# A change to a kernel

A Trainium2 kernel in raw Bass for eight cores. Each change is traced through the code before it is run; then its result is given, and at the end why.

## The inputs

From the reference program:

~~~python
D_MODEL = 2048
BATCH = 4
SEQ = 2048
DEPTH = 1
DEC_BATCH = 128
DEC_SEQ = 4
PAST_LEN = 16384
PAGE_SIZE = 128
POOL_WINDOWS = (2, 4, 8, 16)
N_POOL_GROUPS = len(POOL_WINDOWS)
D_POOL = D_MODEL // 2
POOL_GROUP = D_POOL // N_POOL_GROUPS
POOL_BUF = max(POOL_WINDOWS) - 1
N_HEADS = 4
HEAD_QK = D_MODEL // (2 * N_HEADS)
HEAD_V = D_MODEL // N_HEADS
MLSTM_CHUNK = 64
D_FF = ((8 * D_MODEL // 3 + 255) // 256) * 256
PLE_DIM = 256
EPS = 1e-6
kernel_name = 'hybrid_pool_mlstm_decoder_step'
def setup_inputs(seed: int = 0) -> dict:
    key = jax.random.key(seed)
    ks = jax.random.split(key, 32)
    def nrm(k, shape, scale=1.0):
        return jax.random.normal(k, shape, jnp.float32) * scale
    H, K, V = N_HEADS, HEAD_QK, HEAD_V
    n_in = D_POOL + 2 * H * K + 2 * H * V + 2 * H + 2 * D_MODEL
    return {
        'x_prompt': nrm(ks[0], (BATCH, SEQ, D_MODEL)),
        'x_sample': nrm(ks[1], (DEC_BATCH, DEC_SEQ, D_MODEL)),
        'p_prompt': nrm(ks[2], (DEPTH, BATCH, SEQ, PLE_DIM)),
        'p_sample': nrm(ks[3], (DEPTH, DEC_BATCH, DEC_SEQ, PLE_DIM)),
        'state_pool': nrm(ks[4], (DEPTH, DEC_BATCH, POOL_BUF, D_POOL)),
        'state_C': nrm(ks[5], (DEPTH, DEC_BATCH, H, K, V), 0.5),
        'state_n': nrm(ks[6], (DEPTH, DEC_BATCH, H, K), 0.5),
        'state_m': nrm(ks[7], (DEPTH, DEC_BATCH, H)),
        'g_pre_mix': 1.0 + nrm(ks[8], (DEPTH, D_MODEL), 0.05),
        'w_in': nrm(ks[9], (DEPTH, D_MODEL, n_in), D_MODEL ** -0.5),
        'b_i': nrm(ks[10], (DEPTH, H), 0.1),
        'b_f': jnp.linspace(3.0, 6.0, H, dtype=jnp.float32)[None, :] + nrm(ks[11], (DEPTH, H), 0.1),
        'w_pool_grp': nrm(ks[12], (DEPTH, N_POOL_GROUPS, POOL_GROUP, POOL_GROUP), POOL_GROUP ** -0.5),
        's_pool': 1.0 + nrm(ks[13], (DEPTH, D_POOL), 0.1),
        'g_head': 1.0 + nrm(ks[14], (DEPTH, H, V), 0.05),
        'w_pa': nrm(ks[15], (DEPTH, D_POOL, D_MODEL), D_POOL ** -0.5),
        'w_pb': nrm(ks[16], (DEPTH, H * V, D_MODEL), (H * V) ** -0.5),
        'w_out': nrm(ks[17], (DEPTH, D_MODEL, D_MODEL), D_MODEL ** -0.5),
        'g_post_mix': 1.0 + nrm(ks[18], (DEPTH, D_MODEL), 0.05),
        'g_pre_ffn': 1.0 + nrm(ks[19], (DEPTH, D_MODEL), 0.05),
        'w_gate': nrm(ks[20], (DEPTH, D_MODEL, D_FF), D_MODEL ** -0.5),
        'w_up': nrm(ks[21], (DEPTH, D_MODEL, D_FF), D_MODEL ** -0.5),
        'w_down': nrm(ks[22], (DEPTH, D_FF, D_MODEL), D_FF ** -0.5),
        'g_post_ffn': 1.0 + nrm(ks[23], (DEPTH, D_MODEL), 0.05),
        'w_ple': nrm(ks[24], (DEPTH, PLE_DIM, D_MODEL), PLE_DIM ** -0.5),
        'w_ple_gate': nrm(ks[25], (DEPTH, D_MODEL, D_MODEL), D_MODEL ** -0.5),
    }
~~~

## The kernel

This version passes the check below. Parts that the changes do not touch are left out, as marked.

~~~python
import concourse.bass as bass
import concourse.mybir as mybir
import contextlib
import numpy as np
from concourse.bass_utils import run_bass_kernel_spmd
F32 = mybir.dt.float32
BF16 = mybir.dt.bfloat16
ALU = mybir.AluOpType
AF = mybir.ActivationFunctionType
AX = mybir.AxisListType
DM = 2048
NPFX = 1024
# ... lines 13 to 34 left out
    def up(self, name, *event, by=1):
        self.n[name] = self.n.get(name, 0) + by
        self.value_of[(name, *event)] = self.n[name]
        return self.sem(name), by
    def landed(self, name, *event):
        return self.up(name, *event, by=16)
    def at(self, name, *event):
        return self.sem(name), self.value_of.get((name, *event), 1)
# ... lines 43 to 71 left out
class Pace:
    def __init__(self, gen, rate):
        self.gen, self.rate, self.acc = gen, rate, 0.0
    def tick(self):
        self.acc += self.rate
        while self.acc >= 1.0:
            self.acc -= 1.0
            next(self.gen, None)
    def rest(self):
        for _ in self.gen:
            pass
def flat(t):
    return t.rearrange("p a b -> p (a b)")
# ... lines 85 to 142 left out
        L.ps = ps
        L.x = din("x", [NPFX + T, DM])
        L.xT_in = din("xT", [48, 128, 368])
        L.pT_in = din("pT", [3, 128, 736])
        L.posh = din("posh", [1, HALO])
        L.spoolT = din("spoolT", [4, 128, 2 * NSEQ * 20])
        L.sC = din("sC", [NSEQ, 4, 256, 512])
        L.snT = din("snT", [4, 128, 32])
        L.smT = din("smT", [1, 64])
        L.smP = din("smP", [4, NSEQ])
        L.cst = din("cst", [128, NCONST])
        L.ghT_in = din("ghT", [128, 16])
        L.g_head = din("g_head", [1, 2048])
        L.wig_t = din("wig_t", [128, 128])
        L.wk_t = din("wk_t", [4, 128, 4096])
        L.wq_t = din("wq_t", [8, 128, 2048])
        L.wv_t = din("wv_t", [16, 128, 2048])
        L.wo_t = din("wo_t", [4, 128, 8192])
        L.wu_t = din("wu_t", [8, 128, 2048])
        L.wpool_t = din("wpool_t", [128, 2048])
        L.wmg_t = din("wmg_t", [16, 128, 7168])
        L.wout_t = din("wout_t", [16, 128, 2048])
        L.wgu_t = din("wgu_t", [44, 128, 4096])
        L.wdn_t = din("wdn_t", [16, 128, 5632])
        L.wpg_t = din("wpg_t", [16, 128, 2304])
        L.y_out = dout("y", [48, 128, 368])
        L.poolP = dout("poolP", [128, 120])
        L.CP = dout("CP", [4, 256, 512])
        L.nP = dout("nP", [128, 8])
        L.mP = dout("mP", [1, 4])
        L.poolS = dout("poolS", [4, 128, 480])
        L.CS = dout("CS", [NSEQ, 4, 256, 512])
        L.nS = dout("nS", [4, 128, 32])
        L.mS = dout("mS", [4, NSEQ])
        L.x1s = nc.dram_tensor("x1s", [3, 128, 16 * 368], F32).ap()
        L.fsc = nc.dram_tensor("fsc", [128, DN_KEPT * 368], F32).ap()
        A = L.A = Arena(big, SBUF_BYTES)
        B = Bump(A, 0, SBUF_BYTES)
        L.csb = B.alloc([128, NCONST], F32)
# ... lines 182 to 185 left out
        L.identF, L.tri, L.triS, L.onesS = take(128), take(128), take(64, 64), take(64, 64)
        L.selE, L.selT = take(17, 64), take(64, 16)
        L.gT, L.spT, L.bibc, L.bfbc = take(16), take(8), take(4), take(4)
        L.g1T, L.g2T, L.g3T = take(16), take(16), take(16)
        L.sel = L.selE[:, 0:16]
        L.identB = B.alloc([128, 128], BF16)
        L.onesF = B.alloc([128, 128], F32)
        L.onesB = B.alloc([128, 128], BF16)
        L.ghT = B.alloc([128, 16], F32)
        L.kts = B.alloc([64, 4, 256], BF16)
        L.vts2 = B.alloc([128, 4, 512], BF16)
        L.vts = L.vts2[0:64]
        L.mhalf = B.alloc([128, 1], F32)
        L.gst = B.alloc([128, 17, 16], F32)
        L.dmbS = B.alloc([64, 4], F32)
        L.bLS = B.alloc([64, 4], F32)
        L.mxrow = B.alloc([1, 64], F32)
        L.bLrow = B.alloc([1, 64], F32)
        L.mrun = B.alloc([1, 4], F32)
        L.emf = B.alloc([128, 4], F32)
        L.scr = B.alloc([128, 96], F32)
        L.ssz = B.alloc([128, 64], F32)
        L.wg = B.alloc([128, 16, 8], BF16)
        L.nZ = B.alloc([128, 4, 2], F32)
        L.emR = B.alloc([128, 64], F32)
        L.decR = B.alloc([128, 64], F32)
        L.dec_t = B.alloc([4, 64], F32)
        L.wkS = B.alloc([64, 4], F32)
        L.mnew_sm = B.alloc([16, 4], F32)
        L.mprevT = B.alloc([4, 16], F32)
        L.BD = B.alloc([4, 4, 16], F32)
        L.icnt = B.alloc([128, 4, HALO], F32)
        L.hT = B.alloc([128, 16, HALO + T], BF16)
        o_R1 = L.o_R1 = B.p
        L.bmT = B.alloc([128, 16, T], BF16)
        L.HnM = A.view(o_R1 + 1536, [128, 16, 8, 128], BF16)
        o_R3 = B.p
        L.kT = B.alloc([128, 8, T], BF16)
        L.aT = L.kT
        o_R2 = B.p
        L.wo_ = [B.alloc([128, 16, 512], BF16) for _ in range(2)]
        L.wkq = [A.view(o_R2 + i * 8192, [128, 16, 256], BF16) for i in range(4)]
        o_R4 = B.p
        L.qT = B.alloc([128, 2, 2, T], BF16)
        L.vtok = B.alloc([128, 9, 1024], BF16)
# ... lines 231 to 235 left out
        L.xbuf = [xst[XBUF[i]] for i in range(17)]
        PB = Bump(A, o_R5, o_END)
        L.hTP = PB.alloc([128, 16, NPFX], BF16)
        L.kP = PB.alloc([128, 8, 1024], BF16)
        L.xbf = [A.view(o_R3 + i * 4096, [128, DM], BF16) for i in range(2)]
        L.xjk = A.view(o_R3 + 8192, [128, DM], BF16)
        L.gbuf = A.view(o_R4 + 24576, [128, 9, 32], F32)
        L.pgst = A.view(o_R4 + 24576 + 1152, [128, 8, 4], F32)
        L.psT = [ps[:, i * 1024:(i + 1) * 1024].bitcast(BF16).rearrange("p (a b) -> p a b", a=16) for i in range(2)]
        LB = Bump(A, o_R5, o_END)
        L.Zst = LB.alloc([128, 2, 1024], F32)
        L.Zbf = LB.alloc([128, 2, 1024], BF16)
        L.nbf = LB.alloc([128, 2, 2], BF16)
        o_samp = LB.p
        L.Cb = [LB.alloc([128, 2, 2, 512], BF16) for _ in range(3)]
        L.qe = [LB.alloc([128, 2, 64], BF16) for _ in range(2)]
        L.qn = [LB.alloc([128, 2, 64], F32) for _ in range(2)]
        L.sgo_s = [LB.alloc([128, 4, 64], F32) for _ in range(2)]
        L.Sp_s = [LB.alloc([64, 64], BF16) for _ in range(2)]
        L.ebR = [LB.alloc([128, 64], F32) for _ in range(2)]
        L.ebD = LB.alloc([64, 64], F32)
        L.wkm = LB.alloc([64, 16], F32)
        L.wkmb = [LB.alloc([64, 16], BF16) for _ in range(2)]
        L.nsT = [LB.alloc([128, 2, 16], F32) for _ in range(2)]
        L.hN = LB.alloc([128, 4, 64], F32)
        L.hQ = LB.alloc([128, 4, 64], F32)
        L.dnR = LB.alloc([128, 64], F32)
        L.rsR = LB.alloc([128, 64], F32)
        o_samp_end = LB.p
        L.so = [LB.alloc([128, 512], F32) for _ in range(2)]
        L.bmb = [LB.alloc([128, 512], BF16) for _ in range(3)]
        L.Sp = [LB.alloc([128, 128], BF16) for _ in range(3)]
# ... lines 268 to 355 left out
    def bank(L, i, n=512):
        return L.ps[:, i * 512: i * 512 + n]
# ... lines 358 to 363 left out
def pe_program(pe, L, S):
# ... lines 365 to 431 left out
    def sample_scalars():
# ... lines 433 to 446 left out
        pe.matmul(tps[:, 432:496], L.onesF[0:4, :], flat(L.BD), start=True, stop=True).then_inc(*up("gate_pe", 16, "dec"))
# ... lines 448 to 482 left out
    ins.then_inc(*up("front_pe", "nZ"))
# ... lines 484 to 490 left out
    for j in range(24):
# ... lines 492 to 495 left out
        if j == 3:
            pe.wait_ge(*at("front_dve", "nZ"))
# ... lines 498 to 507 left out
    def sample_prep(h):
# ... lines 509 to 515 left out
        elif h == 2:
            pe.wait_ge(*at("sample_dve", 1, "rs"))
        else:
            pe.wait_ge(*at("sample_dve", h - 1, "Sp"))
            pe.wait_ge(*at("sample_dve", h - 1, "ebR"))
# ... lines 521 to 529 left out
        pe.wait_ge(*at("sample_dve", h, "ebD"))
# ... lines 531 to 536 left out
    def sample_units(v):
        h, s2 = v // 8, v % 8
        pe.wait_ge(*at("Cb%d" % (v % 3), v))
        if v % 8 == 0:
            pe.wait_ge(*at("sample_dve", h, "qn"))
            if h % 2 == 0:
                pe.wait_ge(*at("sample_dve", h + 1, "qn"))
                pe.wait_ge(*at("sample_act", h + 1, "kts"))
            else:
                pe.wait_ge(*at("sample_dve", h - 1, "rs"))
# ... lines 547 to 553 left out
    def sample_fin(h):
# ... lines 555 to 568 left out
        pe.wait_ge(*at("sample_dve", h, "n new"))
# ... lines 570 to 641 left out
    def to_features(pair, i):
        bps = bank(3)[:, 256:512].bitcast(BF16).rearrange("p (a b) -> p a b", b=128)
        pe.wait_ge(*at("step_dve", pair, "bm", i))
        pe.wait_ge(*at("step_dve", pair, "nZ", min(i + 1, 15)))
        if i >= 1:
            pe.wait_ge(*at("step_act", pair, "bmT", i - 1))
        for e4 in range(4):
            ins = pe.transpose(bps[:, e4, :], L.bmb[i % 3][:, e4 * 128:(e4 + 1) * 128], L.identB)
        ins.then_inc(*up("step_pe", pair, "bmT", i))
    def prompt(pair, side):
# ... lines 652 to 654 left out
        def scores(i):
            tt, hp = STEPS[i]
            h, t0 = pair * 2 + hp, tt * 128
            if i >= 1:
                pe.wait_ge(*at("step_dve", pair, "kw", i - 1))
# ... lines 660 to 677 left out
        def chunk(i):
# ... lines 679 to 682 left out
            pe.wait_ge(*at("step_dve", pair, "nbf", i - 2 if i >= 2 else -1))
            pe.wait_ge(*at("step_dve", pair, "Sp", i))
            pe.wait_ge(*at("step_dve", pair, "kw", i))
            if i >= 1:
                pe.wait_ge(*at("step_dve", pair, "nZ", i - 1))
            if i >= 2:
                pe.wait_ge(*at("step_act", pair, "bmT", i - 2))
            for dc in range(2):
                pe.matmul(D, L.qT[:, hp, dc, t0:t0 + 128], L.nbf[:, hp, dc:dc + 1], start=dc == 0, stop=False)
            pe.matmul(D, L.Sp[i % 3], L.onesB[:, 0:1], start=False, stop=True)
            for dc in range(2):
                ins = pe.matmul(un[:, dc:dc + 1], L.kw[i % 3][:, dc * 128:(dc + 1) * 128], L.onesB[:, 0:1], start=True, stop=True)
            ins.then_inc(*up("step_pe", pair, "den", i))
            pe.wait_ge(*at("step_act", pair, "Zbf", i - 2 if i >= 2 else -1))
            if i >= 1:
                pe.wait_ge(*at("step_dve", pair, "bm", i - 1))
            for dc in range(2):
                pe.matmul(N, L.qT[:, hp, dc, t0:t0 + 128], L.Zbf[:, hp, dc * 512:(dc + 1) * 512], start=dc == 0, stop=False)
            pe.matmul(N, L.Sp[i % 3], v, start=False, stop=True).then_inc(*up("step_pe", pair, "num", i))
            if i >= 1:
                pe.wait_ge(*at("step_dve", pair, "Z", i - 1))
            for dc in range(2):
                ins = pe.matmul(bank(5 + dc), L.kw[i % 3][:, dc * 128:(dc + 1) * 128], v, start=True, stop=True)
# ... lines 706 to 709 left out
        for i in range(16):
# ... lines 711 to 719 left out
            side.tick()
# ... lines 721 to 735 left out
    nu = 0
    def free_u(nu):
        if nu < 2:
            pe.wait_ge(*at("step_act", 1, "so", 14 + nu))
        elif nu == 2:
            pe.wait_ge(*at("step_dve", 1, "bm", 15))
        elif nu == 3:
            pe.wait_ge(*at("step_act", 1, "bmT", 15))
        elif nu >= 4:
            pe.wait_ge(*at("pool_act", "bank", nu - 4))
    def mix(g, banks, nu):
        for c in (2 * g, 2 * g + 1):
            for t0, n in CH:
                if g:
                    free_u(nu)
                elif nu >= 4:
                    pe.wait_ge(*at("pool_act", "mix 0", nu - 4))
                b_ = bank(banks[nu % 4], n)
# ... lines 754 to 758 left out
                ins.then_inc(*up("pool_pe", "bank" if g else "mix 0", nu))
                nu += 1
        return nu
    side.rate = 0.6
    for k, c in enumerate(U_ORDER):
        pe.wait_ge(*at(U_IN[k % 5], "u", k))
        for t0 in (0, 368, 736):
            free_u(nu)
            for kc in range(16):
                ins = pe.matmul(bank(ub[nu % 4], 368), L.wur[k % 5][:, kc, :], L.hT[:, kc, t0:t0 + 368],
                                start=kc == 0, stop=kc == 15)
            ins.then_inc(*up("pool_pe", "bank", nu))
            if nu == 1:
                to_features(1, 15)
            nu += 1
            side.tick()
        if c % 2 == 1 and k >= 3:
            if k == 3:
                pe.wait_ge(*at("wpl"))
            nu = mix(c // 2 + 1, ub, nu)
    side.rest()
    it = 0
    for c in range(16):
        w = L.wmg[c % 2]
# ... lines 783 to 797 stand in the diff
                ins = pe.matmul(pgb, w[:, 16 + kc, :], L.hT[:, kc, HALO + t0:HALO + t0 + n], start=kc == 0, stop=kc == 15)
            ins.then_inc(*up("merge_pe", "gb", it))
            if it == 0:
                mix(0, (4, 5, 6, 7), 0)
            if it >= 2:
                pe.wait_ge(*at("merge_dve", "ya", it - 2))
            for kc in range(16):
                ins = pe.matmul(pyb, w[:, 40 + kc, :], L.bmT[:, kc, t0:t0 + n], start=kc == 0, stop=kc == 15)
            ins.then_inc(*up("merge_pe", "yb", it))
            if it == 0:
                pe.wait_ge(*at("pool_act", "mix 0", 5))
            for kc in range(8):
                ins = pe.matmul(pya, w[:, 32 + kc, :], L.aT[:, kc, t0:t0 + n], start=kc == 0, stop=kc == 7)
            ins.then_inc(*up("merge_pe", "ya", it))
# ... lines 812 to 818 left out
    def norm2(c, pb):
        column_sums(c, "acc2", L.acc2[:, 0, 0:CH[c][1]], pb)
    for c in range(3):
        t0, n = CH[c]
        for q in range(8):
            m = c * 8 + q
            bb = (0, 2, 6)[m % 3]
            if q == 1 and c > 1:
                norm2(c - 2, 5)
            if q == 0:
# ... lines 829 to 836 stand in the diff
            for j in range(2):
                for kc in range(16):
                    ins = pe.matmul(bank(bb + j, n), L.wot[2 * q + j][:, kc, :], L.mgT[:, kc, t0:t0 + n], start=kc == 0, stop=kc == 15)
            ins.then_inc(*up("out_pe", "y", m))
            if c > 0 and q == 0:
                norm1(c - 1, 4)
    def state_updates():
        yield
        for u in range(64):
            pe.wait_ge(*at("state_dve", "kw", u))
            if u >= 1:
                pe.wait_ge(*at("state_dve", "C", u - 1))
            for dc in range(2):
                ins = pe.matmul(bank(6 + dc), L.kwm[u % 3][:, dc * 128:(dc + 1) * 128], L.vts2[:, u // 16, :], start=True, stop=True)
# ... lines 851 to 853 left out
    for it, (fc, c) in enumerate(GU_SEQ):
        w = L.wgu[gu_slot(fc)]
        t0, n = CH[c]
        bb = (it % 3) * 2
# ... lines 858 to 866 left out
        for half in range(2):
            for kc in range(16):
                if it == GU_FIRST[c] and half == 0 and kc % 2 == 0:
                    pe.wait_ge(*at("out_act", "h2T", c, kc // 2))
                ins = pe.matmul(bank(bb + half, n), w[:, 16 * half + kc, :], L.h2T[c][:, kc, :], start=kc == 0, stop=kc == 15)
# ... lines 872 to 879 left out
        if it >= 12:
            if it == 12:
                pe.wait_ge(*at("out_dve", "rs2", 2))
            side.tick()
    side.rest()
    def norm3(c):
        n = CH[c][1]
        pe.wait_ge(*at("down_dve", "acc", DN_LAST[c]))
        if c == 0:
            pe.wait_ge(*at("state_dve", "C", 63))
# ... lines 890 to 905 left out
    for it, (b, c) in enumerate(PL_SEQ):
        t0, n = CH[c]
        bb = (it % 3) * 2
        pg, pp = bank(bb, n), bank(bb + 1, n)
# ... lines 910 to 927 left out
def act_program(act, L, S):
# ... lines 929 to 1031 left out
    def sample_prep(h):
# ... lines 1033 to 1035 left out
        if h >= 2:
            act.wait_ge(*at("sample_dve", h - 2, "bmT"))
        act.activation(L.sgo_s[hp], ops, AF.Sigmoid).then_inc(*up("sample_act", h, "sgo"))
# ... lines 1039 to 1043 left out
    def sample_fin(h):
        act.wait_ge(*at("sample_dve", h, "hN"))
        act.activation(L.hQ, L.hN, AF.Square).then_inc(*up("sample_act", h, "hQ"))
        yield
        act.wait_ge(*at("sample_dve", h, "rs"))
# ... lines 1049 to 1059 left out
    def projections(pair, banks, side):
        nb = len(banks)
        j = 0
        for i in range(12):
            if i < 4:
                for t0, n in CH:
                    if j % 2 == 0:
                        act.wait_ge(*at("proj_pe", pair, j))
                        if pair == 1 and j == 0:
                            act.wait_ge(*at("step_pe", 0, "kv", 15))
                            act.wait_ge(*at("sample_dve", 1, "qn"))
                        act.copy(L.qT[:, i // 2, i % 2, t0:t0 + n], bank(banks[j % nb], n)).then_inc(*up("proj_act", pair, j))
                    j += 1
                    if side:
                        side.tick()
            else:
                hp, c = (i - 4) // 4, (i - 4) % 4
                cs = slice(hp * 512 + c * 128, hp * 512 + (c + 1) * 128)
                for t3 in range(3):
# ... lines 1079 to 1087 left out
                    if side:
                        side.tick()
                j += 1
                if side:
                    side.tick()
    def prompt(pair, side):
        bps = bank(3)[:, 256:512].bitcast(BF16).rearrange("p (a b) -> p a b", b=128)
        act.wait_ge(*at("proj_dve", pair, 43))
        act.copy(flat(L.Zbf), flat(L.Zst)).then_inc(*up("step_act", pair, "Zbf", -1))
        def sigmoid_o(i):
            act.wait_ge(*at("step_pe", pair, "o", i))
            if i >= 2:
                act.wait_ge(*at("step_dve", pair, "bm", i - 2))
            act.activation(L.so[i % 2], bank(i % 2), AF.Sigmoid).then_inc(*up("step_act", pair, "so", i))
        def norm_and_state(i):
# ... lines 1103 to 1105 left out
            act.wait_ge(*at("step_dve", pair, "d4", i))
            if i >= 3:
                act.wait_ge(*at("step_pe", pair, "bmT", i - 3))
# ... lines 1109 to 1111 left out
            if tt < 7:
                act.wait_ge(*at("step_dve", pair, "Z", i))
                act.copy(L.Zbf[:, hp, :], L.Zst[:, hp, :]).then_inc(*up("step_act", pair, "Zbf", i))
        def to_features(i):
            tt, hp = STEPS[i]
            h = pair * 2 + hp
            act.wait_ge(*at("step_pe", pair, "bmT", i))
            if pair == 0 and i == 0:
                act.wait_ge(*at("pair_dve", "H moved"))
            act.copy(L.bmT[:, h * 4:(h + 1) * 4, tt * 128:(tt + 1) * 128], bps).then_inc(*up("step_act", pair, "bmT", i))
        sigmoid_o(0)
        for i in range(16):
# ... lines 1124 to 1126 left out
            side.tick()
# ... lines 1128 to 1139 left out
    nu = 0
    def mix(g, banks, nu):
        for c in (2 * g, 2 * g + 1):
            for t0, n in CH:
                act.wait_ge(*at("pool_pe", "bank" if g else "mix 0", nu))
                act.mul(L.aT[:, c, t0:t0 + n], bank(banks[nu % 4], n), L.spT[:, c:c + 1]).then_inc(
                    *up("pool_act", "bank" if g else "mix 0", nu))
                nu += 1
        return nu
    side.rate = 0.6
    for k, c in enumerate(U_ORDER):
        for t0 in (0, 368, 736):
            act.wait_ge(*at("pool_pe", "bank", nu))
# ... lines 1153 to 1155 left out
            act.copy(L.uT[(c // 2) % 2][:, c % 2, t0:t0 + 368], bank(ub[nu % 4], 368)).then_inc(*up("pool_act", "bank", nu))
            nu += 1
            side.tick()
        if c % 2 == 1 and k >= 3:
            nu = mix(c // 2 + 1, ub, nu)
    side.rest()
    it = 0
    for c in range(16):
        for t0, n in ((0, 512), (512, 512), (1024, 64)):
            bb = (it % 2) * 4
            if it == 0:
                mix(0, (4, 5, 6, 7), 0)
            act.wait_ge(*at("merge_pe", "ga", it))
            if it == 0:
# ... lines 1170 to 1176 stand in the diff
    def rsqrt(dst, which, c):
        act.wait_ge(*at("out_dve", which, c))
        act.activation(dst, dst, AF.Ln).then_inc(*up("out_act", which, c, "ln"))
        act.wait_ge(*at("out_act", which, c, "ln"))
        act.activation(dst, dst, AF.Exp, scale=-0.5).then_inc(*up("out_act", which, c))
    def residual(c, q):
        t0, n = CH[c]
        place = X1_AT[c * 8 + q]
        xv = L.x1b[place][:, :, 0:n]
        act.wait_ge(*at("out_dve", "x1", c, q))
        if q == 0:
            if c > 0:
                act.wait_ge(*at("out_pe", "acc2", c - 1))
            act.activation(L.acc2[:, :, 0:n], xv, AF.Square).then_inc(*up("out_act", "sq2", c, q))
        else:
            if q >= 3:
                act.wait_ge(*at("out_dve", "acc2", c, q - 2))
            act.activation(L.sqb[q % 2][:, :, 0:n], xv, AF.Square).then_inc(*up("out_act", "sq2", c, q))
        act.dma_start(out=L.x1s[c][:, 2 * q * n:(2 * q + 2) * n].rearrange("p (a n) -> p a n", a=2), in_=xv).then_inc(
            *landed(X1_OUT[c * 8 + q], c, q))
        if (c, q) == (2, 0):
            act.wait_ge(*at("x1s late", 1, 7))
        for j in range(2):
            k = 2 * q + j
            ins = act.mul(L.h2T[c][:, k, :], xv[:, j, :], L.g2T[:, k:k + 1])
        ins.then_inc(*up("out_act", "h2T", c, q))
    for c in range(3):
        n = CH[c][1]
        for q in range(8):
            m = c * 8 + q
            bb = (0, 2, 6)[m % 3]
            pv = L.ps[:, bb * 512:(bb + 2) * 512].rearrange("p (a b) -> p a b", a=2)[:, :, 0:n]
            if c > 0:
                if q == 0:
                    rsqrt(L.rs1[:, 0:CH[c - 1][1]], "rs1", c - 1)
                else:
                    if q == 1 and c > 1:
                        rsqrt(L.rs2[c - 2][:, 0:CH[c - 2][1]], "rs2", c - 2)
                    residual(c - 1, q - 1)
                    if q == 7:
                        residual(c - 1, 7)
# ... lines 1218 to 1229 left out
    for it, (fc, c) in enumerate(GU_SEQ):
        n = CH[c][1]
        if it == 1:
            rsqrt(L.rs1[:, 0:CH[2][1]], "rs1", 2)
            rsqrt(L.rs2[1][:, 0:CH[1][1]], "rs2", 1)
        if it == 11:
            rsqrt(L.rs2[2][:, 0:CH[2][1]], "rs2", 2)
# ... lines 1237 to 1246 stand in the diff
        act.activation(dst, dst, AF.Ln).then_inc(*up("down_act", "ln", c))
        act.wait_ge(*at("down_act", "ln", c))
        act.activation(dst, dst, AF.Exp, scale=-0.5).then_inc(*up("down_act", "rs3", c))
    def features(c, b):
# ... lines 1251 to 1282 left out
    for it, (b, c) in enumerate(PL_SEQ):
# ... lines 1284 to 1291 left out
        act.activation(L.sg[it % 4][:, 0:n], bank((it % 3) * 2, n), AF.Sigmoid).then_inc(*up("ple_act", it))
# ... lines 1293 to 1295 left out
def dve_program(dve, L, S):
# ... lines 1297 to 1302 left out
    dve.memset(flat(L.gst), 0.0).then_inc(*up("front_dve", "zeros"))
    dve.memset(flat(L.vts2[64:128]), 0.0).then_inc(*up("front_dve", "vts zero"))
# ... lines 1305 to 1457 left out
    dve.wait_ge(*at("front_pe", "nZ"))
    dve.tensor_copy(flat(L.nZ), bank(3, 8)).then_inc(*up("front_dve", "nZ"))
# ... lines 1460 to 1477 left out
    def sample_prep(h):
# ... lines 1479 to 1485 left out
        dve.tensor_tensor(q4(L.qe[hp]), q4(L.qT[:, hp, :, NM:T]), em4, ALU.mult).then_inc(*up("sample_dve", h, "qe"))
        dve.wait_ge(*at("gate_act", 16, "wkS"))
        dve.tensor_scalar(L.wkm, L.sel, L.wkS[:, h:h + 1], None, ALU.mult).then_inc(*up("sample_dve", h, "wkf"))
        dve.wait_ge(*at("sample_dve", h, "wkf"))
        dve.tensor_copy(L.wkmb[hp], L.wkm).then_inc(*up("sample_dve", h, "wkm"))
# ... lines 1491 to 1496 left out
        dve.tensor_copy(L.ebR[hp], mb7[:, 192:256]).then_inc(*up("sample_dve", h, "ebR"))
        dve.tensor_copy(L.vts[:, h, :], L.vtok[0:64, 8, hp * 512:(hp + 1) * 512]).then_inc(*up("sample_dve", h, "vts"))
        dve.wait_ge(*at("sample_dve", h, "qe"))
# ... lines 1500 to 1503 left out
    def sample_fin(h):
# ... lines 1505 to 1509 left out
        dve.tensor_tensor(L.dnR, D, L.ebR[hp], ALU.max).then_inc(*up("sample_dve", h, "d0"))
        dve.wait_ge(*at("sample_dve", h, "d0"))
        dve.scalar_tensor_tensor(L.dnR, D, -1.0, L.dnR, ALU.mult, ALU.max).then_inc(*up("sample_dve", h, "d1"))
        dve.wait_ge(*at("sample_dve", h, "d1"))
        dve.reciprocal(L.dnR, L.dnR).then_inc(*up("sample_dve", h, "d2"))
        dve.wait_ge(*at("sample_dve", h, "d2"))
        dve.tensor_tensor(L.hN, NT, L.dnR.unsqueeze(1).broadcast_to([128, 4, 64]), ALU.mult).then_inc(*up("sample_dve", h, "hN"))
        dve.tensor_tensor(nv, nv, L.decR[:, h * 16:(h + 1) * 16].unsqueeze(1).broadcast_to([128, 2, 16]), ALU.mult).then_inc(
            *up("sample_dve", h, "n dec"))
        dve.wait_ge(*at("sample_dve", h, "n dec"))
        dve.tensor_tensor(flat(nv), flat(nv), npn, ALU.add).then_inc(*up("sample_dve", h, "n new"))
        yield
        dve.wait_ge(*at("sample_pe", h, "sq"))
        dve.tensor_scalar(L.rsR, mb7[:, 352:416], 1.0 / 512, EPS, ALU.mult, ALU.add).then_inc(*up("sample_dve", h, "rs"))
        dve.wait_ge(*at("sample_act", h, "hQ"))
        dve.wait_ge(*at("sample_pool", h, "sgo"))
        dve.tensor_tensor(L.hN, L.hN, L.sgo_s[hp], ALU.mult).then_inc(*up("sample_dve", h, "h o"))
        dve.wait_ge(*at("sample_dve", h, "h o"))
        dve.wait_ge(*at("sample_act", h, "rs"))
        dve.tensor_tensor(L.bmT[:, h * 4:(h + 1) * 4, NM:T], L.hN, L.rsR.unsqueeze(1).broadcast_to([128, 4, 64]), ALU.mult).then_inc(
# ... lines 1530 to 1538 left out
    def projections(pair, banks, side):
        nb = len(banks)
        j = 0
        for i in range(12):
            if i < 4:
                for t0, n in CH:
# ... lines 1545 to 1548 left out
                    if side:
                        side.tick()
            else:
                hp, c = (i - 4) // 4, (i - 4) % 4
                cs = slice(hp * 512 + c * 128, hp * 512 + (c + 1) * 128)
                for t3 in range(3):
# ... lines 1555 to 1563 left out
                    if side:
                        side.tick()
                dve.wait_ge(*at("proj_pe", pair, j))
                if pair == 1 and i == 4:
                    for k in range(2):
                        dve.wait_ge(*at("CP%d" % k, 0))
                dve.tensor_copy(L.Zst[:, hp, :].rearrange("p (d e) -> p d e", d=2)[:, :, c * 128:(c + 1) * 128],
                                bank(banks[j % nb], 256).rearrange("p (d e) -> p d e", d=2)).then_inc(*up("proj_dve", pair, j))
                j += 1
                if side:
                    side.tick()
    def prompt(pair, side):
# ... lines 1576 to 1579 left out
        dve.tensor_copy(L.nbf, L.nZ[:, pair * 2:pair * 2 + 2, :]).then_inc(*up("step_dve", pair, "nbf", -1))
        def scores(i):
# ... lines 1582 to 1586 left out
            dve.scalar_tensor_tensor(L.Sp[i % 3], mA[:, 0:128], L.gst[:, slot, h:h + 1], L.tri, ALU.mult, ALU.mult).then_inc(
                *up("step_dve", pair, "Sp", i))
            dve.tensor_scalar(L.kw[i % 3], ktr[:, 0:256], L.gst[:, slot, 4 + h:5 + h], None, ALU.mult).then_inc(
                *up("step_dve", pair, "kw", i))
        def chunk(i):
# ... lines 1592 to 1596 left out
            dve.tensor_scalar(d3, D, L.gst[:, slot, 8 + h:9 + h], None, ALU.max).then_inc(*up("step_dve", pair, "d3", i))
            dve.wait_ge(*at("step_dve", pair, "d3", i))
            dve.scalar_tensor_tensor(d3, D, -1.0, d3, ALU.mult, ALU.max).then_inc(*up("step_dve", pair, "d3b", i))
            dve.wait_ge(*at("step_dve", pair, "d3b", i))
            dve.reciprocal(d4, d3).then_inc(*up("step_dve", pair, "d4", i))
            dve.scalar_tensor_tensor(L.nZ[:, h, :], L.nZ[:, h, :], dec, un, ALU.mult, ALU.add).then_inc(
                *up("step_dve", pair, "nZ", i))
            dve.wait_ge(*at("step_pe", pair, "kv", i))
            dve.wait_ge(*at("step_act", pair, "Zbf", i - 2 if i >= 2 else -1))
            Z = L.Zst[:, hp, :]
            dve.scalar_tensor_tensor(Z, Z, dec, L.ps[:, 5 * 512:7 * 512], ALU.mult, ALU.add).then_inc(
                *up("step_dve", pair, "Z", i))
            if tt < 7:
                dve.wait_ge(*at("step_dve", pair, "nZ", i))
                dve.tensor_copy(L.nbf[:, hp, :], L.nZ[:, h, :]).then_inc(*up("step_dve", pair, "nbf", i))
            else:
                dve.wait_ge(*at("step_dve", pair, "Z", i))
                dve.wait_ge(*at("gate_act", "emf"))
                dve.tensor_scalar(Z, Z, L.emf[:, h:h + 1], None, ALU.mult).then_inc(*up("step_dve", pair, "C out", hp))
                dve.tensor_scalar(L.nZ[:, h, :], L.nZ[:, h, :], L.emf[:, h:h + 1], None, ALU.mult).then_inc(
                    *up("step_dve", pair, "n out", hp))
        scores(0)
        scores(1)
        for i in range(16):
# ... lines 1621 to 1625 left out
            dve.scalar_tensor_tensor(L.bmb[i % 3], N, col(i, 4), L.so[i % 2], ALU.mult, ALU.mult).then_inc(
                *up("step_dve", pair, "bm", i))
            side.tick()
# ... lines 1629 to 1642 left out
    side.rest()
    side = Pace(samples(1), 0.75)
    prompt(1, side)
    dve.wait_ge(*at("pool_dve", "cnt", 0))
    def window_means(k, c):
# ... lines 1648 to 1653 stand in the diff
        dve.tensor_copy(e[:, j, :, 15:19], u[:, HALO + NM:HALO + T].rearrange("p (s j) -> p s j", j=4)).then_inc(
            *up("pool_dve", "ext", c))
        cur, step, bi = u[:, 0:HALO + NM], 1, 0
        while step < w:
            nxt = L.sab[bi]
            if step > 1:
                dve.wait_ge(*at("pool_dve", "sum", c, step // 2))
# ... lines 1661 to 1666 stand in the diff
        dve.wait_ge(*at("pool_dve", "head", c))
        if k >= 4:
            dve.wait_ge(*at("pool_pe", "bank", MIX_LAST[g + 2]))
        dve.tensor_tensor(z[:, 0:HALO], hd[:, 0:HALO], u[:, HALO:2 * HALO], ALU.subtract)
        dve.scalar_tensor_tensor(z[:, HALO:NM], cur[:, 2 * HALO:], 1.0 / w, u[:, 2 * HALO:HALO + NM], ALU.mult, ALU.subtract).then_inc(
# ... lines 1672 to 1677 left out
            dve.tensor_tensor(nxt[:, :, step:19], cur[:, :, step:19], cur[:, :, 0:19 - step], ALU.add).then_inc(
                *up("pool_dve", "esum", c, step))
            cur, step, bi = nxt, step * 2, bi ^ 1
        dve.wait_ge(*at("pool_dve", "esum", c, w // 2))
        dve.scalar_tensor_tensor(z[:, NM:T].rearrange("p (s j) -> p s j", j=4), cur[:, :, 15:19], 1.0 / w, e[:, j, :, 15:19],
# ... lines 1683 to 1690 stand in the diff
    for c in range(16):
        for t0, n in ((0, 512), (512, 512), (1024, 64)):
            bb = (it % 2) * 4
            sa, sb = L.sga[(it + 1) % 2][:, 0:n], L.sgb[(it + 1) % 2][:, 0:n]
            dve.wait_ge(*at("merge_pe", "yb", it))
# ... lines 1696 to 1702 stand in the diff
            dve.wait_ge(*at("merge_dve", "ya", it))
            dve.tensor_tensor(L.mgT[:, c, t0:t0 + n], sa, sb, ALU.add).then_inc(*up("merge_dve", "mg", it))
            it += 1
    def add1(c, q):
# ... lines 1707 to 1712 left out
    def add2(c, q):
        n = CH[c][1]
        a2 = L.acc2[:, :, 0:n]
        dve.wait_ge(*at("out_act", "sq2", c, q))
        if q >= 2:
            dve.wait_ge(*at("out_dve", "acc2", c, q - 1))
        dve.tensor_tensor(a2, a2, L.sqb[q % 2][:, :, 0:n], ALU.add).then_inc(*up("out_dve", "acc2", c, q))
    def fold(which, acc, c):
        n = CH[c][1]
        dve.wait_ge(*at("out_dve", which, c, 7))
        dve.tensor_tensor(acc[:, 0, 0:n], acc[:, 0, 0:n], acc[:, 1, 0:n], ALU.add).then_inc(*up("out_dve", which, c))
# ... lines 1724 to 1727 left out
    def residual(c, q):
        n = CH[c][1]
        m = c * 8 + q
        y, xv = L.yp[m % NYP][:, :, 0:n], L.x1b[X1_AT[m]][:, :, 0:n]
        dve.wait_ge(*at("out_act", "y", m))
        if q == 0:
            dve.wait_ge(*at("out_act", "rs1", c))
        for j in range(2):
            k = 2 * q + j
            ins = dve.scalar_tensor_tensor(y[:, j, :], y[:, j, :], L.g1T[:, k:k + 1], L.rs1[:, 0:n], ALU.mult, ALU.mult)
        ins.then_inc(*up("out_dve", "y", c, q))
        dve.wait_ge(*at("out_dve", "y", c, q))
        dve.wait_ge(*(at("xp late", 1, 7) if X1_AT[m] >= 3 else at(X1_IN[m], c, q)))
        dve.tensor_tensor(xv, y, xv, ALU.add).then_inc(*up("out_dve", "x1", c, q))
    for c in range(3):
        for q in range(8):
            if c > 0:
                if q == 0:
                    if c == 2:
                        add1(1, 7)
                    fold("acc1", L.acc1, c - 1)
                    if c == 2:
                        add2(0, 7)
                        fold("acc2", L.acc2, 0)
                    mean_eps(L.rs1, "rs1", "acc1", c - 1, 4)
                else:
                    if q == 1 and c > 1:
                        mean_eps(L.rs2[c - 2], "rs2", "acc2", c - 2, 5)
                    residual(c - 1, q - 1)
                    if q >= 2:
                        add1(c, q - 1)
                    if q >= 3:
                        add2(c - 1, q - 2)
                    if q == 7:
                        residual(c - 1, 7)
                        add2(c - 1, 6)
            elif q >= 1:
                add1(0, q)
    def state_updates():
# ... lines 1767 to 1776 left out
        for u in range(64):
            cf = flat(L.Cs[u % 3])
            dve.wait_ge(*at("state_pe", u))
            dve.wait_ge(*at("Cs%d" % (u % 3), "in", u))
            dve.scalar_tensor_tensor(cf, cf, L.decR[:, u:u + 1], L.ps[:, 6 * 512:8 * 512], ALU.mult, ALU.add).then_inc(
                *up("state_dve", "C", u))
# ... lines 1783 to 1791 left out
    for it, (fc, c) in enumerate(GU_SEQ):
        n = CH[c][1]
        bb = (it % 3) * 2
        if it == 0:
            add1(2, 7)
            fold("acc1", L.acc1, 2)
            add2(1, 7)
            fold("acc2", L.acc2, 1)
        if it == 1:
            mean_eps(L.rs1, "rs1", "acc1", 2, 6)
            mean_eps(L.rs2[1], "rs2", "acc2", 1, 7)
        if it == 11:
            mean_eps(L.rs2[2], "rs2", "acc2", 2, 7)
# ... lines 1805 to 1810 left out
        dve.tensor_tensor(s_, bank(bb, n), r_, ALU.mult).then_inc(*up("gu_dve", "gate", it))
        dve.wait_ge(*at("gu_pe", 1, it))
        dve.tensor_tensor(u_, bank(bb + 1, n), r_, ALU.mult).then_inc(*up("gu_dve", "up", it))
        dve.wait_ge(*at("gu_dve", "up", it))
        dve.wait_ge(*at("gu_act", it))
        if it == 12:
            for q in range(5, 8):
# ... lines 1818 to 1832 stand in the diff
    def mean_eps3(c):
        n = CH[c][1]
        dve.wait_ge(*at("down_pe", "acc3", c))
        if c > 0:
            dve.wait_ge(*at("down_dve", "f", c - 1, 15))
# ... lines 1838 to 1884 left out
def pool_program(pool, L, S):
# ... lines 1886 to 1888 left out
    def key_load(q):
        pool.dma_start(out=flat(L.wkq[q]), in_=L.wk_t[q]).then_inc(*landed("wk%d" % q, 0))
# ... lines 1891 to 1903 left out
    pool.dma_start(out=flat(L.wg), in_=L.wig_t).then_inc(*landed("wig"))
# ... lines 1905 to 1913 left out
    def ring_load(pair, i):
        s = i % L.nring[pair]
        pool.dma_start(out=flat(L.ring_of[pair][s]), in_=L.q_or_v(pair, i)).then_inc(*landed("ring%d" % s, pair, i))
    def wo_load(pair, k):
# ... lines 1918 to 1923 left out
        pool.dma_start(out=flat(L.wo_[hp][:, part * 8:(part + 1) * 8, :]), in_=L.wo_t[h][:, part * 4096:(part + 1) * 4096]).then_inc(
            *landed("wo%d%d" % (hp, part), h))
    def state_load(v):
# ... lines 1927 to 1929 left out
        for k in range(2):
            pool.dma_start(out=L.Cb[v % 3][:, k], in_=L.sC[2 * s2 + k, h].rearrange("(dc p) e -> p dc e", p=128)).then_inc(
# ... lines 1932 to 1949 left out
    def projections(pair, pre, side):
        nr = L.nring[pair]
        for i in range(pre, nr):
            if pair == 0 and i == 0:
                pool.wait_ge(*at("front_pe", "nZ"))
                pool.wait_ge(*at("front_dve", "halo"))
            if pair == 1:
                pool.wait_ge(*(at("step_pe", 0, "kv", 15), at("step_act", 0, "bmT", 15))[i - 4])
# ... lines 1958 to 1968 left out
    def prompt(pair, side):
# ... lines 1970 to 1977 left out
        for i in range(16):
# ... lines 1979 to 1985 left out
            pool.wait_ge(*at("step_dve", pair, "d4", i))
# ... lines 1987 to 1997 left out
            if pair == 1 and i == 14:
# ... lines 1999 to 2001 left out
                pool.dma_start(out=flat(L.wpl), in_=L.wpool_t).then_inc(*landed("wpl"))
    def u_load(k):
        pool.dma_start(out=flat(L.wur[k % 5]), in_=L.wu_t[U_ORDER[k]]).then_inc(*landed(U_IN[k % 5], "u", k))
# ... lines 2005 to 2023 left out
    for k, c in enumerate(U_ORDER):
# ... lines 2025 to 2027 left out
        if k == 1:
            pool.wait_ge(*at("step_act", 1, "bmT", 15))
        if 1 <= k < 5:
            part = slice((k - 1) * 1792, k * 1792)
            pool.dma_start(out=flat(L.wmg[0])[:, part], in_=L.wmg_t[0][:, part]).then_inc(*landed("wmg0", 0))
# ... lines 2033 to 2035 left out
        pool.wait_ge(*at("pool_act", "bank", U_EVAC[3 * k + 2]))
# ... lines 2037 to 2043 left out
    def out_load(b):
        pool.dma_start(out=flat(L.wot[b]), in_=L.wout_t[b]).then_inc(*landed("wout%d" % (b // 2)))
# ... lines 2046 to 2049 left out
    pool.dma_start(out=flat(L.wmg[1]), in_=L.wmg_t[1]).then_inc(*landed("wmg1", 1))
    for c in range(16):
        if c + 2 < 16:
            pool.wait_ge(*at("merge_pe", "ya", 3 * c + 2))
            pool.dma_start(out=flat(L.wmg[c % 2]), in_=L.wmg_t[c + 2]).then_inc(*landed("wmg%d" % (c % 2), c + 2))
        if c == 4:
            pool.wait_ge(*at("sample_dve", 3, "bmT"))
            for k in range(2):
                pool.wait_ge(*at("ns%d" % k, "out", 2 + k))
                pool.wait_ge(*at("CP%d" % k, 1))
        if 4 <= c < 13:
            out_load(c - 4)
        if c == 14:
            pool.wait_ge(*at("merge_pe", "ya", 44))
            for b in range(9, 12):
                out_load(b)
    pool.wait_ge(*at("merge_pe", "ya", 47))
    for b in range(12, 15):
        out_load(b)
    pool.wait_ge(*at("merge_dve", "mg", 47))
    out_load(15)
    def gu_load(fc):
        for k in range(4):
            part = slice(k * 1024, k * 1024 + 1024)
            pool.dma_start(out=flat(L.wgu[gu_slot(fc)])[:, part], in_=L.wgu_t[fc][:, part]).then_inc(
# ... lines 2075 to 2082 left out
    def down_load(b):
        for k in range(4):
            part = slice(k * 1408, k * 1408 + 1408)
            pool.dma_start(out=flat(L.wdt[b % 4])[:, part], in_=L.wdn_t[b][:, part]).then_inc(*landed("wdn%d" % (b % 4), b))
# ... lines 2087 to 2098 left out
    def ple_load(b):
        for k in range(2):
            part = slice(k * 1152, k * 1152 + 1152)
            pool.dma_start(out=flat(L.wpt[b % 6])[:, part], in_=L.wpg_t[b][:, part]).then_inc(*landed("wpt%d" % (b % 6), b))
# ... lines 2103 to 2117 left out
def sp_program(sp, L, S):
# ... lines 2119 to 2125 left out
    sp.dma_start(out=flat(L.icnt)[:, 0:HALO], in_=L.posh.partition_broadcast(128).rearrange("p a b -> p (a b)")).then_inc(
# ... lines 2127 to 2137 left out
    def samples(pair):
        for h in (pair * 2, pair * 2 + 1):
# ... lines 2140 to 2144 left out
            sp.dma_start(out=flat(L.nsT[hp]), in_=L.snT[h]).then_inc(*landed("ns%d" % hp, "in", h))
            yield
            yield
        for h in (pair * 2, pair * 2 + 1):
            for _ in range(8):
                yield
            sp.wait_ge(*at("sample_dve", h, "n new"))
# ... lines 2152 to 2157 stand in the diff
            "p a b -> p (a b)")).then_inc(*landed("gh", pair))
# ... lines 2159 to 2168 stand in the diff
    side.rate = 12.0 / 42
    for _ in range(44):
        side.tick()
# ... lines 2172 to 2179 stand in the diff
        if c % 2 == 0:
            if g == 3:
                sp.wait_ge(*at("step_pe", 1, "kv", 15))
                sp.wait_ge(*at("sample_dve", 3, "qn"))
            if g < 2:
# ... lines 2185 to 2190 stand in the diff
            sp.wait_ge(*at("pool_pool", "psst", c))
            sp.dma_start(out=L.poolS[g], in_=flat(L.psst)).then_inc(*landed("poolS", g))
    side.rest()
    sp.dma_start(out=L.poolP, in_=flat(L.ppst)).then_inc(*landed("poolP"))
    def x1_load(m):
        c, q, place, last = m // 8, m % 8, X1_AT[m], X1_LAST[m]
        if m == 0:
            sp.wait_ge(*at("merge_pe", "ya", 47))
# ... lines 2199 to 2204 left out
    def state_in(u):
        sp.dma_start(out=L.Cs[u % 3], in_=L.sC[u % 16, u // 16].rearrange("(dc p) e -> p dc e", p=128)).then_inc(
            *landed("Cs%d" % (u % 3), "in", u))
    def state_updates():
# ... lines 2209 to 2212 left out
        for u in range(64):
            sp.wait_ge(*at("state_dve", "C", u))
            sp.dma_start(out=L.CS[u % 16, u // 16].rearrange("(dc p) e -> p dc e", p=128), in_=L.Cs[u % 3]).then_inc(
# ... lines 2216 to 2221 left out
    for it in range(len(GU_SEQ)):
        if 1 <= it < 6:
            x1_load(18 + it)
        if it >= 12:
            side.tick()
# ... lines 2227 to 2239 left out
    def x2_loads(c):
        n = CH[c][1]
        sp.wait_ge(*at("down_pe", "f", DN_SEQ.index((15, c))))
        for q in range(4):
# ... lines 2244 to 2247 left out
            sp.dma_start(out=flat(L.x2c[c][:, 4 * q:4 * q + 4, :]), in_=L.x1s[c][:, 4 * q * n:(4 * q + 4) * n]).then_inc(
# ... lines 2249 to 2262 left out
    for k in range(2):
        sp.wait_ge(*at("ns%d" % k, "out", 2 + k))
        sp.wait_ge(*at("CP%d" % k, 1))
# ... lines 2266 to 2418 left out
~~~

## The check

Each version is built for the chip and then run in the instruction-level simulator with its race detector on. The run must end, and the outputs must be finite and agree with the reference within bounds. A version can fail by a data race, a semaphore race, a deadlock, NaN or inf, wrong values, a read of memory that it has not written, or a refusal by the build. The simulator fills memory that was never written with NaN and refuses most reads of bytes that still belong to an earlier tile.

## Change 1, to the kernel above

~~~diff
--- before.py
+++ after.py
@@ -783,15 +783,15 @@
         pe.wait_ge(*at("wmg%d" % (c % 2), c))
         for t0, n in ((0, 512), (512, 512), (1024, 64)):
             bb = (it % 2) * 4
-            pga, pgb, pya, pyb = (bank(bb + k, n) for k in range(4))
-            if it == 0:
-                pe.wait_ge(*at("pool_act", "bank", nu - 1))
-                pe.wait_ge(*at("sample_dve", 3, "bmT"))
+            pya, pgb, pga, pyb = (bank(bb + k, n) for k in range(4))
             if it >= 2:
                 pe.wait_ge(*at("merge_act", "a", it - 2))
             for kc in range(16):
                 ins = pe.matmul(pga, w[:, kc, :], L.hT[:, kc, HALO + t0:HALO + t0 + n], start=kc == 0, stop=kc == 15)
             ins.then_inc(*up("merge_pe", "ga", it))
+            if it == 0:
+                pe.wait_ge(*at("pool_act", "bank", nu - 1))
+                pe.wait_ge(*at("sample_dve", 3, "bmT"))
             if it >= 2:
                 pe.wait_ge(*at("merge_act", "b", it - 2))
             for kc in range(16):
@@ -829,8 +829,9 @@
                 pe.wait_ge(*at("merge_dve", "mg", 45 + c))
             if m == 0:
                 pe.wait_ge(*at("merge_act", "b", 46))
-            if m in (1, 2):
-                pe.wait_ge(*at("merge_dve", "ya", 45 + m))
+                pe.wait_ge(*at("merge_dve", "ya", 46))
+            if m == 2:
+                pe.wait_ge(*at("merge_dve", "ya", 47))
             if m >= 3:
                 pe.wait_ge(*at("out_act", "y", m - 3))
             pe.wait_ge(*at("wout%d" % q))
@@ -1170,7 +1171,7 @@
                 act.wait_ge(*at("pool_pool", "psst", 1))
             if it >= 2:
                 act.wait_ge(*at("merge_dve", "mg", it - 2))
-            act.activation(L.sga[(it + 1) % 2][:, 0:n], bank(bb, n), AF.Sigmoid).then_inc(*up("merge_act", "a", it))
+            act.activation(L.sga[(it + 1) % 2][:, 0:n], bank(bb + 2, n), AF.Sigmoid).then_inc(*up("merge_act", "a", it))
             act.wait_ge(*at("merge_pe", "gb", it))
             act.activation(L.sgb[(it + 1) % 2][:, 0:n], bank(bb + 1, n), AF.Sigmoid).then_inc(*up("merge_act", "b", it))
             it += 1
@@ -1237,10 +1238,8 @@
         s_ = L.sil[it % 2][:, 0:n]
         act.wait_ge(*at("gu_dve", "gate", it))
         act.activation(s_, s_, AF.Silu).then_inc(*up("gu_act", it))
-        if 1 <= it < 8:
+        if 1 <= it < 9:
             residual(2, it - 1)
-            if it == 7:
-                residual(2, 7)
     def rsqrt3(c):
         dst = L.rs3[:, 0:CH[c][1]]
         act.wait_ge(*at("down_dve", "rs3", c))
@@ -1648,6 +1647,8 @@
         g, j = c // 2, c % 2
         w = WINDOW[g]
         u, z, e = L.uT[g % 2][:, j, :], L.zT[g % 2][:, j, :], L.ext[g % 2]
+        side.tick()
+        side.tick()
         for t3 in range(3):
             dve.wait_ge(*at("pool_act", "bank", U_EVAC[3 * k + t3]))
         dve.wait_ge(*at("ext%d" % (g % 2), g))
@@ -1661,6 +1662,7 @@
             dve.tensor_tensor(nxt[:, step:], cur[:, step:], cur[:, 0:HALO + NM - step], ALU.add).then_inc(
                 *up("pool_dve", "sum", c, step))
             cur, step, bi = nxt, step * 2, bi ^ 1
+        side.tick()
         hd = L.sab[bi]
         dve.wait_ge(*at("pool_dve", "sum", c, w // 2))
         dve.tensor_tensor(hd[:, 0:HALO], cur[:, HALO:2 * HALO], L.icnt[:, g, :], ALU.mult).then_inc(*up("pool_dve", "head", c))
@@ -1683,8 +1685,6 @@
                                  ALU.mult, ALU.subtract).then_inc(*up("pool_dve", "z", c))
     side.rate = 0.6
     for k, c in enumerate(U_ORDER):
-        for _ in range(3):
-            side.tick()
         window_means(k, c)
     side.rest()
     it = 0
@@ -1696,7 +1696,7 @@
             dve.wait_ge(*at("merge_act", "b", it))
             dve.tensor_tensor(sb, sb, bank(bb + 3, n), ALU.mult).then_inc(*up("merge_dve", "yb", it))
             dve.wait_ge(*at("merge_pe", "ya", it))
-            dve.tensor_tensor(sa, sa, bank(bb + 2, n), ALU.mult).then_inc(*up("merge_dve", "ya", it))
+            dve.tensor_tensor(sa, sa, bank(bb, n), ALU.mult).then_inc(*up("merge_dve", "ya", it))
             if it == 0:
                 dve.wait_ge(*at("pool_pool", "ppst", 1))
                 dve.wait_ge(*at("pool_pool", "psst", 1))
@@ -1818,15 +1818,13 @@
                 dve.wait_ge(*at(X1_OUT[16 + q], 2, q))
             dve.wait_ge(*at("out_act", "h2T", 2, 7))
         dve.tensor_tensor(L.actc[c][:, fc, :], s_, u_, ALU.mult).then_inc(*up("gu_dve", "act", it))
-        if 1 <= it < 8:
+        if 1 <= it < 9:
             residual(2, it - 1)
             if it >= 3:
                 add2(2, it - 2)
-            if it == 7:
-                residual(2, 7)
-                add2(2, 6)
-                add2(2, 7)
-                fold("acc2", L.acc2, 2)
+        if it == 9:
+            add2(2, 7)
+            fold("acc2", L.acc2, 2)
         if it >= 12:
             side.tick()
     side.rest()
@@ -2152,6 +2150,11 @@
             sp.dma_start(out=L.nS[h], in_=flat(L.nsT[h % 2])).then_inc(*landed("ns%d" % (h % 2), "out", h))
             yield
             yield
+    def state_out(h):
+        pair, hp = h // 2, h % 2
+        sp.wait_ge(*at("step_dve", pair, "C out", hp))
+        sp.dma_start(out=L.CP[h].rearrange("(dc p) e -> p dc e", p=128),
+                     in_=L.Zst[:, hp, :].rearrange("p (d e) -> p d e", d=2)).then_inc(*landed("CP%d" % hp, pair))
     def prompt(pair, side):
         sp.wait_ge(*at("proj_pe", pair, PROJ_LAST[10]))
         sp.dma_start(out=flat(L.gh), in_=L.g_head[:, pair * 1024:(pair + 1) * 1024].partition_broadcast(128).rearrange(
@@ -2159,10 +2162,8 @@
         for i in range(16):
             tt, hp = STEPS[i]
             h = pair * 2 + hp
-            if tt == 7:
-                sp.wait_ge(*at("step_dve", pair, "C out", hp))
-                sp.dma_start(out=L.CP[h].rearrange("(dc p) e -> p dc e", p=128),
-                             in_=L.Zst[:, hp, :].rearrange("p (d e) -> p d e", d=2)).then_inc(*landed("CP%d" % hp, pair))
+            if tt == 7 and pair == 0:
+                state_out(h)
             side.tick()
     side = Pace(samples(0), 0.75)
     prompt(0, side)
@@ -2172,8 +2173,6 @@
     side.rest()
     side = Pace(samples(1), 0.75)
     prompt(1, side)
-    sp.wait_ge(*at("step_dve", 1, "n out", 1))
-    sp.dma_start(out=L.nP, in_=flat(L.nZ)).then_inc(*landed("out"))
     side.rate = 0.6
     for k, c in enumerate(U_ORDER):
         g = c // 2
@@ -2185,6 +2184,11 @@
                 sp.wait_ge(*at("pool_dve", "z", 2 * g + 5))
                 sp.wait_ge(*at("pool_pool", "psst", 2 * g + 5))
             sp.dma_start(out=L.ext[g % 2].rearrange("p a b c -> p (a b c)"), in_=L.spoolT[g]).then_inc(*landed("ext%d" % (g % 2), g))
+        if k == 2:
+            sp.wait_ge(*at("step_dve", 1, "n out", 1))
+            sp.dma_start(out=L.nP, in_=flat(L.nZ)).then_inc(*landed("out"))
+            state_out(2)
+            state_out(3)
         for _ in range(3):
             side.tick()
         if c % 2 == 1:
~~~

### Trace

1. The hunks, in order.
 - PE merge: `pga` moves from bank bb to bb+2 and `pya` from bb+2 to bb. At it 0 the two waits (`pool_act` "bank" nu-1, `sample_dve` 3 "bmT") move below the ga matmuls.
 - PE out phase: `ya` 46 is awaited at m=0, `ya` 47 at m=2.
 - ACT merge: the first sigmoid reads bank bb+2.
 - ACT GU: `residual(2, 7)` moves from it 7 to it 8.
 - DVE `window_means`: two ticks at its head, one after the sums; the loop's three ticks go.
 - DVE merge: the ya product reads bank bb.
 - DVE GU: `residual(2,7)` and `add2(2,6)` move to it 8; `add2(2,7)` and `fold` to it 9.
 - SP: `state_out`; the pair 1 CP writes and nP move to k == 2 of the U loop.

2. Bank agreement in the merge. PE writes ga into bb+2, and ACT "a" reads `bank(bb + 2, n)`. PE writes ya into bb, and DVE "ya" reads `bank(bb, n)`. gb stays in bb+1 and yb in bb+3. For it >= 2, ga waits `merge_act` "a" it-2, the reader of the same bank; ya waits `merge_dve` "ya" it-2, also the right reader. At it 1, bb=4 and ga writes bank 6. `mix(0, (4,5,6,7), 0)` used bank 6 at nu=2, and PE waited `pool_act` "mix 0" 5 before ya of it 0. The steady state holds.

3. ga of it 0 goes into bank 2 without the wait for the last evacuation. The U phase has 24 units and three mixes of 6, so nu ends at 42. `free_u(41)` waits for evacuation 37, so 38 to 41 may still be read by ACT: all four banks of `ub`. Is bank 2 in `ub`? The Trainium skill's PSUM page makes TensorE writing a bank that ScalarE reads a collision, so this decides the hunk. The definition of `ub` is left out.
 - `free_u` 0 and 1 wait for "so" 14 and 15, read from `bank(i % 2)`: banks 0 and 1.
 - nu 3 waits for "bmT" 15: bank 3.
 - nu 2 waits for "bm" 15, which frees the bank of `N`.
 - Z takes banks 5 and 6; the sample path uses mb7.
 - So `N` and the score tile (`mA`, `ktr`) are most plausibly in banks 2 and 4, in an order that the printed lines do not fix.
 A named list `ub`, beside the literal `(4, 5, 6, 7)`, fits (0, 1, 4, 3) better than a plain 0 to 3. With bank 2 as the score bank, its last DVE reader is "kw" 15, and PE waits for it in `chunk(15)`. This stays the main open point.

4. The other duty of the moved waits. "bmT" of sample 3 protects the yb operand and bank 7; "bank" nu-1 protects banks 0, 1, 3 and perhaps 4. First users after ga: gb into bank 1, mix 0 into 4 to 7, yb into 3, ya into 0. All are issued after the new place. ga reads only `w`, awaited by `wmg0`, and `hT`.

5. Out phase. it 46 has bb=0, it 47 has bb=4. m=0 writes banks 0 and 1: ya 46 and gb 46, closed by `ya` 46 and `b` 46. m=1 writes 2 and 3: ga 46 was read by ACT before "b" 46, on a strict FIFO engine; yb 46 was multiplied before "ya" 46 on DVE. m=2 writes 6 and 7: `ya` 47 comes after DVE's `b` 47 wait, so it covers ga 47 and yb 47. `norm1(0, 4)` writes bank 4, whose ya 47 was awaited at m=2. No bank is left open.

6. GU counts. ACT does q=0..7 at it 1..8. DVE does residual q=0..7 at it 1..8 and `add2` q=1..6 at it 3..8, then q=7 and the fold at it 9; q=0 is ACT's square into `acc2`. None is lost or doubled. ACT q=7 at it 8 waits `acc2` (2,5), done by DVE at it 7, and `x1` (2,7), done by DVE at the end of it 8 after `gu_act` 8, which ACT has already given. DVE's `add2(2,7)` at it 9 waits for a square from ACT it 8. `sqb[1]` is rewritten only after acc2 q=5. No cycle between these two.

7. Does PE need the fold earlier? The fold now needs PE's it 9. `mean_eps(L.rs2[2], ...)` and its `rsqrt` stay at it 11, and PE waits for "rs2" 2 at it 12. PE's `norm2` call for c=2 is left out; a place at it 10 or 11 is safe, one before it 9 would hang. DVE's "h2T" 2,7 wait stands at it 12, where the c=2 work appears to begin, later than ACT's it 8.

8. DVE tick placement. Rate and total are unchanged. DVE's third tick of k now follows the wait for evacuations 3k to 3k+2. PE's tick 3k+3 follows U(k,2), and ACT's follows its evacuation, so a sample step on that tick finds the three units already issued. Could PE wait, at tick 3k+1 or 3k+2, on a DVE step at 3k+3? Sixteen ticks at 0.75 give 12 steps in the prompt, by SP's yields two preps, eight units and the two halves of fin(2). The U phase then carries units of h=3 and fin(3). Its first unit waits for `rs` of 2, in the earlier twelve. SP loads ext before its own ticks of k, so the ext wait does not close a circle. The sums write `sab`, and `head` still waits for the last sum after the tick.

9. SP moves. Removed with the block at k=0: "C out" and "n out" ahead of the first ext load. The g == 3 load keeps `kv` 15 and `qn` 3, the explicit guards of its bytes. At k == 2, "n out" 1 comes from DVE's prompt, independent of the U loop. Who reuses `Zst` before CP lands? Pool waits for `CP%d` 1 at merge c == 4, before `out_load`, so the later DMA is still covered. DVE's pair 1 reload waits for CP of pair 0, which keeps its place. `nZ` has its own allocation.

10. Weighing. The new bank map is consistent in all three engines, and the counts close. The riskiest access is ga of it 0 into bank 2, ahead of evacuations 38 to 41. No printed line closes it fully; the `free_u` waits and the use of `ub` point to bank 2 lying outside the U ring, with `kw` 15 as the line that frees it. If it lay inside, the failure would be a PSUM race. The forecast is a pass, with that as the leading doubt.

Verdict before the run: it passes the check (chance of passing: 77 in 100).

### Result

The version passed the check.

## Why change 1 passed

A near version failed with a data race:

~~~text
PsumBankConflict: PSUM bank conflict (core 0): PE WRITE(ps) and the earlier DVE READ(ps) both use PSUM bank 0, partitions 0-31, and nothing orders them: the earlier instruction is DVE instruction #873 and engine PE is only synchronized with DVE instructions through #871.
Prior Instruction I-23619 : DVE TensorTensor out=[dt.float32@big_set+38072:[[53200, 128], [1, 512]]] in=[dt.float32@big_set+38072:[[53200, 128], [1, 512]], dt.float32@ps_set:[[4096, 128], [1, 512]]] op=AluOpType.mult  update:S[merge_dve]++1
[cut]
~~~

From that version to this one:

~~~diff
--- before.py
+++ after.py
@@ -830,6 +830,7 @@
             if m == 0:
                 pe.wait_ge(*at("merge_act", "b", 46))
-            if m in (1, 2):
-                pe.wait_ge(*at("merge_dve", "ya", 45 + m))
+                pe.wait_ge(*at("merge_dve", "ya", 46))
+            if m == 2:
+                pe.wait_ge(*at("merge_dve", "ya", 47))
             if m >= 3:
                 pe.wait_ge(*at("out_act", "y", m - 3))
~~~

The change makes `pya` `bank(bb)`. At it 46 bb is 0, so DVE's ya product reads bank 0, which ACT's "a" sigmoid read before. The out phase writes banks 0 and 1 first, at m=0. Its other printed waits before that write are `mg` 45, "b" 46 and `wout0`, whose weight loads Pool issues at merge c 4 and 5. `mg` 45 comes before DVE's yb and ya products of it 46, and "b" 46 orders PE with ACT, not with those two products. The line that closes bank 0 is the new `pe.wait_ge(*at("merge_dve", "ya", 46))` under m == 0.

The near version still had `if m in (1, 2):`, so it waited for ya 46 only at m=1, after m=0 had written bank 0. Its message fits: a PE write and an earlier DVE `TensorTensor` mult reading 512 columns of bank 0, updating `merge_dve`, DVE #873, with PE synchronized only through #871. Counting mg 45, yb 46, ya 46, the pair is likely mg 45 as #871 and ya 46 as #873.

At m=1 banks 2 and 3 are covered too: ACT read ga 46 before "b" 46, and DVE's yb 46 precedes ya 46. At m=2, ya 47 covers banks 6 and 7.

The rule is in the message, and the Trainium skill's PSUM page agrees: engines sharing a bank and quadrant must be ordered, here by a semaphore wait.

On a chip. No chip run of this version is shown, and a pass in the simulator leaves that open.

The trace in hindsight. The forecast was right. Step 5 decided it: bank 0 at m=0 is "closed by `ya` 46 and `b` 46", and the wait for `ya` 46 there is the very line the near version lacks. Step 10 ranked another access as riskiest.

Step 8 is false in "two preps, eight units and the two halves of fin(2)". SP's printed loop yields twice per head, so the twelve prompt steps are 4 + 8. fin(2) falls on steps 13 and 14, in the U phase, so `rs` of 2 is not "in the earlier twelve".

Step 3 guessed the contents of `ub` and the score bank from left-out lines. The result settles that doubt in the simulator: ga of it 0 into bank 2 raised no conflict. Step 7 rested on an unseen `norm2` call; the run ended, so no hang there.

To carry over. When a change swaps which PSUM banks hold which products, recheck the next phase's first writer of each bank: it must be ordered after the new last reader, here by a wait at or before the trip that first writes the bank.
